# A change to a kernel

A Trainium2 kernel in raw Bass. Each change is traced through the code before it is run; then its result is given, and at the end why.

## The inputs

From the reference program:

~~~python
D_MODEL = 1024
BATCH = 1
SEQ = 256
DEPTH = 2
HEAD_DIM = 64
ROPE_DIM = HEAD_DIM // 4
ROPE_THETA = 500000.0
NORM_EPS = 1e-6
Q_BLOCK = 128
A_HEADS = D_MODEL // 128
A_WIDTH = A_HEADS * HEAD_DIM
A_PATTERNS = ((128, 1), (512, 4), (2048, 16))
B_WIDTH = D_MODEL - A_WIDTH
B_GROUP = 16
B_GROUPS = B_WIDTH // B_GROUP
B_STATE = 64
DT_MIN = 1e-3
DT_MAX = 1e-1
C_HEADS = D_MODEL // HEAD_DIM
C_NOPE = HEAD_DIM - ROPE_DIM
C_VDIM = HEAD_DIM
C_LATENT = D_MODEL // 4
IDX_HEADS = 8
IDX_DIM = 64
TOPK_MAX = 256
C_SPLITS = (C_HEADS * ROPE_DIM, C_HEADS * C_NOPE, C_LATENT, ROPE_DIM, IDX_HEADS * IDX_DIM, IDX_DIM)
C_IN = sum(C_SPLITS) + IDX_HEADS
FF_DENSE = ((8 * D_MODEL // 3 + 127) // 128) * 128
N_EXPERTS = 8
TOP_K_EXPERTS = 2
FF_EXPERT = 7 * D_MODEL // 2
kernel_name = 'hybrid_dilated_s5_dsa_moe_adaln'
~~~

The reference program's inputs, by name, type and shape:

~~~text
x: float32 [1, 256, 1024]
c: float32 [1, 1024]
w_ada: float32 [2, 1024, 6144]
b_ada: float32 [2, 6144]
g_mix: float32 [2, 1024]
g_ffn: float32 [2, 1024]
g_final: float32 [1024]
e_w_in: float32 [1, 1024, 2048]
e_w_out: float32 [1, 1024, 1024]
s5_a_re: float32 [1, 32, 64]
s5_a_im: float32 [1, 32, 64]
s5_log_dt: float32 [1, 32]
s5_b_re: float32 [1, 32, 64, 16]
s5_b_im: float32 [1, 32, 64, 16]
s5_c_re: float32 [1, 32, 16, 64]
s5_c_im: float32 [1, 32, 16, 64]
s5_d: float32 [1, 32, 16]
s5_w_glu: float32 [1, 512, 512]
s5_b_glu: float32 [1, 512]
ff_w_gate: float32 [1, 1024, 2816]
ff_w_up: float32 [1, 1024, 2816]
ff_w_down: float32 [1, 2816, 1024]
o_w_in: float32 [1, 1024, 1880]
o_w_out: float32 [1, 1024, 1024]
mla_g_kv: float32 [1, 256]
mla_w_uk: float32 [1, 256, 16, 48]
mla_w_uv: float32 [1, 256, 16, 64]
moe_w_router: float32 [1, 1024, 8]
moe_b_router: float32 [1, 8]
moe_w_gate: float32 [1, 8, 1024, 3584]
moe_w_up: float32 [1, 8, 1024, 3584]
moe_w_down: float32 [1, 8, 3584, 1024]
~~~

## The kernel

This version passes the check below. Parts that the changes do not touch are left out, as marked.

~~~python
import numpy as np
from contextlib import ExitStack
import concourse.bass as bass
from concourse import mybir
F32 = mybir.dt.float32
F32R = mybir.dt.float32r
U32 = mybir.dt.uint32
I32 = mybir.dt.int32
ALU = mybir.AluOpType
ACT = mybir.ActivationFunctionType
AX = mybir.AxisListType
P = 128
D = 1024
S = 256
NT = S // P
KD = D // P
EPS = 1e-6
HD = 64
ROPE = HD // 4
# ... lines 20 to 27 left out
LAT = D // 4
# ... lines 29 to 31 left out
FW = 512
# ... lines 33 to 35 left out
E = 8
# ... lines 37 to 39 left out
CHUNK, NB = 1024, 4
NCI = 4
NS0, NS1 = 5, 7
# ... lines 43 to 61 left out
C_HM = C_SIN + NT * HALF
# ... lines 63 to 90 left out
        self.nc, self.base, self.size = nc, base, size
# ... lines 92 to 102 left out
    def wait(self):
        if self.reg is None:
            self.eng.wait_ge(self.sem, self.n)
        else:
            self.eng.wait_ge(self.sem, self.reg * self.per + self.n)
# ... lines 108 to 114 left out
def trunk(nc, A, out):
    ctx = ExitStack()
    with ctx:
# ... lines 118 to 123 left out
        gate_row = sb("gate_row", [P, 2, D])
# ... lines 125 to 128 left out
        mod_a = sb("mod_a", [P, 2, KD])
        mod_b = sb("mod_b", [P, 2, KD])
        stat = sb("stat", [P, 32])
        eps = sb("eps", [P, 1])
# ... lines 133 to 139 left out
        AT_UT, AT_ADA, AT_WIDE, AT_WORK = 0, KD * S, KD * S + 6 * D, KD * S + 6 * D + 2 * SLOT
        WORK = 9600
        base = (nc.sbuf_base + 31) // 32 * 32
        arena = sb("arena", [P, AT_WORK + WORK])
        at = Places(nc, base, AT_WORK + WORK).at
        uT = at("uT", AT_UT, [P, KD, S])
# ... lines 146 to 149 left out
        w_hi = at("w_hi", AT_WIDE, [P, NB, CHUNK], F32R)
        w_lo = at("w_lo", AT_WIDE + NB * CHUNK, [P, NB, CHUNK], F32R)
        ps = [ctx.enter_context(nc.psum_tensor(f"ps{i}", [P, 512], F32)) for i in range(8)]
# ... lines 153 to 175 left out
        flat_uT = uT[:, :, :].rearrange("p a b -> p (a b)")
        rope_buf = work[:, WORK - 256:WORK].rearrange("p (a h d) -> p a h d", a=2, h=C_HEADS)
        W0 = Region(work, WORK - 256)
        hn = W0.take(NT, D)
# ... lines 180 to 188 left out
        WA = Region(ada, 6 * D)
# ... lines 190 to 193 left out
        catT = WA.take(KD, S)
# ... lines 195 to 224 left out
        x_in = sem("x_in")
# ... lines 226 to 236 left out
        late_in = sem("late_in")
        fill = [sem(f"slot{i}_filled") for i in range(NS1)]
        weights_used = sem("weights_used")
        ada_done = sem("ada_done")
        part_ready = sem("part_ready")
        hi_ready, lo_ready, chunk_done = sem("hi_ready"), sem("lo_ready"), sem("chunk_done")
# ... lines 243 to 245 left out
        mod_ready = sem("mod_ready")
        gate_ready = sem("gate_ready")
        h_ready = sem("h_ready")
        rms_ready = sem("rms_ready")
        hn_ready = sem("hn_ready")
        hnT_done = sem("hnT_done")
        uT_ready = sem("uT_ready")
        mix_out_done = sem("mix_out_done")
        out_stored = sem("out_stored")
        tables_ready = sem("tables_ready")
        y_final = sem("y_final")
# ... lines 257 to 268 left out
        router_done = sem("router_done")
# ... lines 270 to 279 left out
        x_hi_ready = sem("x_hi_ready")
        x_ready = sem("x_ready")
        midT_hi_ready = sem("midT_hi_ready")
        experts_done = sem("experts_done")
# ... lines 284 to 288 left out
        scatter_added = sem("scatter_added")
        eps_ready = sem("eps_ready")
        final_steps = sem("final_steps")
        stat_ready = sem("stat_ready")
        W1 = Region(work, WORK - 256)
        q_tok = W1.take(NT, C_HEADS, HD)
        ctxT = q_tok.rearrange("p t h d -> p (t h d)").rearrange("p (k s) -> p k s", k=KD)
        AT_X = AT_WORK + W1.at
        kcat = W1.take(NT, C_HEADS, HD)
        ckvT = W1.take(2, S)
        qiT = W1.take(4, S)
        kiT = W1.take(S)
        score = W1.take(KW)
        assert W1.at >= NT * D + 2 * KD * S
        x_hi = at("x_hi", AT_X, [P, KD, S], F32R)
        x_lo = at("x_lo", AT_X + KD * S, [P, KD, S], F32R)
        ckr = W1.take(NT, LAT + ROPE)
        q_i = W1.take(NT, IH, HD)
        k_iw = W1.take(NT, 2 * HD + IH)
        selneg = W1.take(KW)
        kr_t = W1.take(ROPE)
        top8 = W1.take(NT, 8)
        parts1 = ada[:, 0:4 * 512].rearrange("p (i n) -> p i n", i=4)
        parts2 = kcat.rearrange("p t h d -> p (t h d)")[:, 0:2 * 512].rearrange("p (i n) -> p i n", i=2)
        WA1 = Region(ada, 6 * D)
        qT1 = WA1.take(8, S)
        kT1 = WA1.take(8, S)
        v1 = WA1.take(NT, D)
        W2 = Region(work, WORK, NT * D + 2 * KD * S)
# ... lines 318 to 347 left out
        final_y = hn
# ... lines 349 to 366 left out
        n_item = [0]
# ... lines 368 to 373 left out
        def ada_item(layer, sec, half):
            a = sec * D + half * 512
            got = item(w_ada[layer, :, a:a + 512], KD, 512, "ada")
            ada_items.append((got, (layer * 6 + sec) * KD + half * 4))
        def e_in_item(i):
            return item(A["e_w_in"][0, :, i * 512:(i + 1) * 512], KD, 512, "weights")
        HALVES = [(sec, half) for sec in (0, 1, 3, 4, 2, 5) for half in range(2)]
        for sec, half in HALVES[:4]:
# ... lines 382 to 385 left out
        for sec, half in HALVES[4:]:
            ada_item(0, sec, half)
        e_out = [item(A["e_w_out"][0, :, i * 512:(i + 1) * 512], KD, 512, "weights") for i in range(2)]
        def ff_pieces(kind, b, slot, n=FW):
            if kind in ("gate", "up"):
                return [(block_ap(slot, KD, n), kp(A["ff_w_" + kind][0])[:, :, bass.ds(b * FW, n)])]
            return [(block_ap(slot, n // P, D), kp(A["ff_w_down"][0, bass.ds(b * FW, n), :]))]
        FFK = ("gate", "down", "up")
        ff_slot = {k: (n_item[0] + j) % NS0 for j, k in enumerate(("gate", "up", "down"))}
        n_item[0] += 3
        def ff_static(kinds, b, n=FW):
            return {k: push(ff_slot[k], ff_pieces(k, b, ff_slot[k], n), "split") for k in kinds}
        ff_first = ff_static(("gate", "up"), 0)
        for sec, half in HALVES[:2]:
            ada_item(1, sec, half)
        static_before = list(stream)
        ff_fill1 = {k: fills[ff_slot[k]] for k in FFK}
        ff_last1 = {k: last[ff_slot[k]] for k in FFK}
        ff_chunks1 = users["split"]
        ff_chunk = {k: NCI * j for j, k in enumerate(FFK)}
# ... lines 406 to 413 left out
        for sec, half in HALVES[2:4]:
            ada_item(1, sec, half)
        o_cols = [(0, 256), (256, 384), (640, 384), (1024, 272), (1296, 512), (1808, 72)]
        o_in = [item(A["o_w_in"][0, :, a:a + n], KD, n, "split") for a, n in o_cols]
# ... lines 418 to 423 left out
        for sec, half in ((2, 0), (2, 1), (3, 0), (3, 1), (4, 0), (4, 1), (5, 0), (5, 1)):
            ada_item(1, sec, half)
        o_out = [item(A["o_w_out"][0, :, i * 512:(i + 1) * 512], KD, 512, "weights") for i in range(2)]
# ... lines 427 to 449 left out
        out_tok = out.rearrange("o (t p) d -> p (o t) d", p=P)
# ... lines 451 to 494 left out
        def _(sp):
# ... lines 496 to 557 left out
            sp.wait_ge(tables_ready, 1)
            with sp.If(sp.value_load(job_tab[0:1, 2 * E:2 * E + 1], min_val=0, max_val=E) > 0):
                with sp.Fori(0, E) as e:
                    n_e = sp.value_load(job_tab[0:1, bass.ds(e, 1)], min_val=0, max_val=S)
                    with sp.If(n_e > OVER):
                        job = sp.value_load(job_tab[0:1, bass.ds(e + E, 1)], min_val=E, max_val=2 * E)
# ... lines 564 to 572 stand in the diff
            par = lambda i: s5_p[:, i, :]
            def mul(o, a, b):
                step.wait()
                return step(nc.gpsimd.tensor_tensor(o, a, b, ALU.mult))
            def add(o, a, b):
# ... lines 578 to 635 left out
            pool.wait_ge(h_ready, 12)
            pool.dma_start(gate_row[:, 0, :], A["g_final"].unsqueeze(0).broadcast_to([P, D])).then_inc(late_in, 16)
        @block.tensor
        def _(pe):
            mm = nc.tensor.matmul
# ... lines 641 to 647 stand in the diff
                mm(o, xh, wl, start=False, stop=False)
                return mm(o, xl, wh, start=False, stop=stop)
            def tr(o, i):
                n = i.shape[0]
                return nc.tensor.transpose(o, i, ident[0:n, 0:n])
# ... lines 653 to 661 left out
            def matvec(i, bank):
                (ap, got), row = ada_items[i]
                arrived(got)
                for k in range(KD):
                    j = 32 * (k % 4)
                    w = mm(ps[bank][j:j + 32, :], c_col[:, k:k + 1].broadcast_to([P, 32]), ap[:, k, :],
                           start=k < 4, stop=False, tile_position=(0, j))
                    if k == 0:
                        release(w)
                for q in range(4):
                    j = 32 * q
                    w = mm(ps[bank][j:j + 32, q * P:(q + 1) * P], ident[0:BROWS, row + q:row + q + 1].broadcast_to([BROWS, 32]),
                           bias_rows[0:BROWS, :], start=False, stop=True, tile_position=(0, j))
                w.then_inc(ada_done, 1)
            def columns_of(i, part, bank, c):
                pe.wait_ge(part_ready, i + 1)
                for q in range(4):
                    w = mm(ps[bank][:, c + q:c + q + 1], part[:, q * P:(q + 1) * P], sel_col, start=True, stop=True)
                return w
# ... lines 681 to 712 stand in the diff
                for t in range(NT):
# ... lines 714 to 744 left out
            pe.wait_ge(eps_ready, 1)
            mm(ps[6][:, 0:G_S5], row_one, row_dt, start=True, stop=True).then_inc(dt_ready, 1)
            pe.wait_ge(cols_ready, 1)
            pe.wait_ge(bias_in, 16)
            pe.wait_ge(consts_in, 16)
# ... lines 750 to 756 stand in the diff
            matvec(3, 7)
            columns_of(2, parts0[:, 2, :], 4, 8)
            columns_of(3, parts0[:, 3, :], 4, 12).then_inc(mod_summed, 1)
            pe.wait_ge(part_ready, 4)
            s5_transposes()
            pe.wait_ge(uT_ready, 8)
            def s_proj(c):
                ap, got = e_in[3]
# ... lines 765 to 867 left out
            for pair in range(A_HEADS // 2):
# ... lines 869 to 876 left out
                for hh in (a, a + 1):
# ... lines 878 to 880 left out
                    else:
                        pe.wait_ge(part_ready, 4 + hh)
# ... lines 883 to 911 stand in the diff
                    for j, k in enumerate(ks):
                        w = mm3(o, xh(k, t), xl(k, t), rhs(w_hi, c, j), rhs(w_lo, c, j),
                                first and j == 0, final and j == len(ks) - 1)
                w.then_inc(chunk_done, 1)
            def halves(n):
# ... lines 917 to 928 stand in the diff
                    for i in range(n // P):
                        w = tr(ps[2 + t][:, i * P:(i + 1) * P], mid[:, t, i * P:(i + 1) * P])
# ... lines 931 to 950 left out
            def ff_block(i, first, n=FW):
# ... lines 952 to 956 left out
# ... lines 957 to 988 stand in the diff
# ... lines 989 to 1058 left out
            for pair in range(C_HEADS // 2):
# ... lines 1060 to 1068 left out
                ada_step(pair)
# ... lines 1070 to 1086 stand in the diff
            mm(ps[5][:, E:2 * E], tri, member(1), start=True, stop=False)
            mm(ps[5][:, E:2 * E], ones, member(0), start=False, stop=True)
            mm(ps[5][:, 2 * E:3 * E], ones, member(0), start=True, stop=False)
            mm(ps[5][:, 2 * E:3 * E], ones, member(1), start=False, stop=True).then_inc(pos_done, 1)
# ... lines 1091 to 1110 left out
                def project(kind, b, bank):
                    for c in range(NCI):
                        chunk_mm(chunks(kind, b) + c, c, [ps[bank][:, :]], eh, el, (2 * c, 2 * c + 1), halves(512), 512,
                                 c == 0, c == NCI - 1)
# ... lines 1115 to 1177 left out
        def _(act):
# ... lines 1179 to 1224 left out
            def s5_weights():
                for i, (dst, scale) in enumerate(((s5_bT[:, 0], 1.0), (s5_bT[:, 1], 1.0), (s5_cT[:, 0], 1.0),
                                                  (s5_cT[:, 1], -1.0), (s5_cT[:, 2], -1.0))):
                    bank = ps[(5, 6, 7, 7, 4)[i]]
                    act.wait_ge(s5_padT, (1, 2, 3, 3, 4)[i])
                    fn(dst, bank[:, :].rearrange("p (t q) -> p t q", t=4), ACT.Copy, scale=scale).then_inc(s5_wT_ready, 1)
            def part_out(i, part, bank, summed=0):
                act.wait_ge(ada_done, i + 1)
                if summed:
                    act.wait_ge(mod_summed, summed)
                fn(part, ps[bank][:, :], ACT.Copy).then_inc(part_ready, 1)
# ... lines 1236 to 1267 stand in the diff
                w = w_hi[0:n, c, 0:src.free_size()]
                fn(w, src, ACT.Copy).then_inc(hi_ready, 1)
            def arrived(slot, value):
                act.wait_ge(fill[slot], value)
# ... lines 1272 to 1291 left out
            def probsT_out(n):
# ... lines 1293 to 1295 left out
                fn(pT[:, n % 2, :], ps[2 + n % 2][:, 0:KW], ACT.Copy).then_inc(pT_ready, 1)
            norm_stats(0)
            for i in range(2):
                part_out(i, parts0[:, i, :], 4 + i)
# ... lines 1300 to 1306 stand in the diff
                act.wait_ge(proj_done, 1 + i)
                fn(s_inT[:, 2 * i:2 * i + 2, :], ps[2 + i][:, :].rearrange("p (c s) -> p c s", c=2), ACT.Copy).then_inc(vs_ready, 1)
# ... lines 1309 to 1364 left out
            def ff_block(i, w=FW):
# ... lines 1366 to 1369 left out
                item_high(q + NCI, *v("down"), moe_chunk)
# ... lines 1371 to 1392 stand in the diff
                if j in (1, 2):
                    act.wait_ge(chunk_done, proj_end(j))
                    for t in range(NT):
                        fn(q_tok[:, t, 8 * j - 8:8 * j, ROPE:], heads(ps[2 * j + t][:, 0:384], 8), ACT.Copy).then_inc(nope_done, 1)
# ... lines 1397 to 1400 left out
                if j == 4:
                    act.wait_ge(chunk_done, proj_end(j))
                    for t in range(NT):
                        fn(q_i[:, t, :, ROPE:], heads(ps[t][:, :], 8)[:, :, ROPE:], ACT.Copy).then_inc(nope_done, 1)
            for j in range(6):
                q, (slot, value, _) = o_in[j][1][2], o_in[j][1]
                chunk = ff_chunk_of(o_cols[j][1])
# ... lines 1408 to 1421 stand in the diff
                act.wait_ge(kv_done, i + 1)
                fn(kcat[:, t, 8 * half:8 * half + 8, ROPE:], heads(ps[4 + i][:, 0:384], 8), ACT.Copy).then_inc(kn_ready, 1)
            for i in range(2):
                act.wait_ge(idxT_done, i + 1)
                fn(qiT[:, 2 * i:2 * i + 2, :], ps[4 + i][:, :].rearrange("p (c s) -> p c s", c=2), ACT.Copy).then_inc(idxT_ready, 1)
# ... lines 1427 to 1438 left out
            for pair in range(C_HEADS // 2):
# ... lines 1440 to 1449 left out
                    exps(n + 3, True)
# ... lines 1451 to 1458 stand in the diff
            UF = FB * NT
            def slots_in(g):
                for i in range(2):
                    act.wait_ge(gather_done, g * 2 + (i + 1))
                    for k in range(4 * i, 4 * i + 4):
                        w = fn(x_e[:, k, :], ps[6 + i][:, (k % 4) * P:(k % 4 + 1) * P], ACT.Identity, scale=mod_a[:, 1, k:k + 1],
                               bias=mod_b[:, 1, k:k + 1])
# ... lines 1466 to 1530 left out
        def _(dve):
# ... lines 1532 to 1534 left out
            def chained(ins):
                step(ins)
                step.wait()
            V.memset(row_one, 1.0)
            V.memset(eps[:, :], EPS).then_inc(eps_ready, 1)
            def columns(i, layer, summed, bank):
                dve.wait_ge(mod_summed, summed)
                m = ps[bank][:, 0:2 * KD].rearrange("p (a k) -> p a k", a=2)
                step(V.tensor_copy(mod_b[:, i, :], m[:, 0, :]))
                V.scalar_tensor_tensor(mod_a[:, i, :], m[:, 1, :], 1.0, g_col[:, 2 * i + layer, :], ALU.add,
                                       ALU.mult).then_inc(mod_ready, 1)
            def low(q, c, src, n=P):
                dve.wait_ge(hi_ready, q + 1)
                f = src.free_size()
                V.tensor_tensor(w_lo[0:n, c, 0:f], src, w_hi[0:n, c, 0:f].bitcast(F32), ALU.subtract).then_inc(lo_ready, 1)
# ... lines 1550 to 1575 stand in the diff
                step(V.tensor_tensor(a, x1, cos(t, n), ALU.mult))
# ... lines 1577 to 1595 left out
            def weights_sum(n, l1):
# ... lines 1597 to 1599 left out
                if not l1:
                    for t in range(NT):
                        x = sm[:, q, KOFF[t]:KOFF[t] + KEYS[t]]
                        c = cst[:, C_CNT + KOFF[t]:C_CNT + KOFF[t] + KEYS[t]]
                        step(V.tensor_tensor_reduce(out=x, in0=x, in1=c, scale=1.0, scalar=0.0, op0=ALU.mult, op1=ALU.add,
# ... lines 1605 to 1623 stand in the diff
            chained(V.tensor_tensor(par(ANG), par(LI), par(DT), ALU.mult))
            V.tensor_scalar(par(KK), par(ANG), 1 / (2 * np.pi), ROUND, ALU.mult, ALU.add).then_inc(s5_x, 1)
# ... lines 1626 to 1640 left out
            def level(n):
# ... lines 1642 to 1650 left out
                chained(V.tensor_tensor(c1, c0, er, ALU.mult))
# ... lines 1652 to 1658 stand in the diff
                w = V.tensor_tensor(s1, s1, t, ALU.add)
# ... lines 1660 to 1670 left out
            for o, a, b, c, d, last_op in ((FR, NR, LR, AI, LI, ALU.add), (FI, AI, LR, NR, LI, ALU.subtract)):
# ... lines 1672 to 1677 left out
                else:
# ... lines 1679 to 1685 stand in the diff
                dve.wait_ge(nope_done, i + 1)
# ... lines 1687 to 1727 left out
            for pair in range(A_HEADS // 2):
# ... lines 1729 to 1734 left out
                for c in ((), (0, 1), (2, 3), ())[pair]:
# ... lines 1736 to 1738 left out
                    chained(V.reciprocal(t, t))
# ... lines 1740 to 1750 stand in the diff
                for t in range(NT):
# ... lines 1752 to 1770 left out
            mids((FB - 1) * NT, ff_last["down"][2], FL)
# ... lines 1772 to 1780 stand in the diff
                if j == 0:
                    for t in range(NT):
                        dve.wait_ge(chunk_done, proj_end(0))
# ... lines 1784 to 1790 left out
            for j in range(6):
                q, slot = o_in[j][1][2], o_in[j][1][0]
                chunk = ff_chunk_of(o_cols[j][1])
# ... lines 1794 to 1806 stand in the diff
                kk = k_iw[:, t, :]
# ... lines 1808 to 1854 left out
            for pair in range(C_HEADS // 2):
# ... lines 1856 to 1858 left out
                if pair + 1 < C_HEADS // 2:
                    mask_max(n + 2, selneg)
# ... lines 1861 to 1871 stand in the diff
            step(V.memset(possel[:, :, E:E + 1], -1.0))
            step(V.memset(comb[:, :, E:E + 1], 0.0))
            step.wait()
# ... lines 1875 to 1992 left out
            def scattered(job, t, half, bank):
                dve.wait_ge(scatter_done, job * 4 + (2 * t + half + 1))
                y = h[:, t, half * 512:(half + 1) * 512]
                V.tensor_tensor(y, y, ps[bank][:, :], ALU.add).then_inc(scatter_added, 1)
# ... lines 1997 to 2018 left out
            n_jobs = n_over + E
            for half in range(2):
# ... lines 2021 to 2037 stand in the diff
# ... lines 2038 to 2056 left out
~~~

## The check

Each version is built for the chip and then run in the instruction-level simulator with its race detector on. The run must end, and the outputs must be finite and agree with the reference within bounds. A version can fail by a data race, a semaphore race, a deadlock, NaN or inf, wrong values, a read of memory that it has not written, or a refusal by the build. The simulator fills memory that was never written with NaN and refuses most reads of bytes that still belong to an earlier tile.

## Change 1, to the kernel above

~~~diff
--- before.py
+++ after.py
@@ -564,9 +564,10 @@
                         for m in range(NI):
                             moe_wait(m, job)
                             moe_load(m, e)
-            sp.wait_ge(y_final, 2)
-            sp.dma_start(out_tok, final_y).then_inc(out_stored, 16)
-            sp.wait_ge(out_stored, 16)
+            for t in range(NT):
+                sp.wait_ge(y_final, t + 1)
+                sp.dma_start(out_tok[:, t, :], final_y[:, t, :]).then_inc(out_stored, 16)
+            sp.wait_ge(out_stored, 16 * NT)
         @block.gpsimd
         def _(pool):
             step = Steps(pool, pool_steps)
@@ -641,7 +642,7 @@
             pending = [False]
             def release(w):
                 if pending[0]:
-                    w.then_inc(weights_used, 1)
+                    w.then_inc(weights_used, int(pending[0]))
                     pending[0] = False
             def mm3(o, xh, xl, wh, wl, start, stop):
                 mm(o, xh, wh, start=start, stop=False)
@@ -681,32 +682,15 @@
             def gate_of(i, part, bank):
                 pe.wait_ge(part_ready, i + 1)
                 mm(ps[bank][:, :], sel_col.broadcast_to([P, P]), part, start=True, stop=True).then_inc(mod_summed, 1)
-            def norm(n):
-                for t in range(NT):
-                    pe.wait_ge(hn_ready, NT * n + t + 1)
-                    for k in range(KD):
-                        c = (k % 2) * S + t * P
-                        w = tr(ps[k // 2][:, c:c + P], hn[:, t, k * P:(k + 1) * P])
-                        if t == 0 and k == 0:
-                            release(w)
-                        if t == NT - 1 and k % 2:
-                            w.then_inc(hnT_done, 1)
+            def norm(n, t, base=0):
+                pe.wait_ge(hn_ready, NT * n + t + 1)
+                for k in range(KD):
+                    c = (k % 2) * S + t * P
+                    w = tr(ps[base + k // 2][:, c:c + P], hn[:, t, k * P:(k + 1) * P])
+                    if k % 2:
+                        w.then_inc(hnT_done, 1)
             def arrived(got):
                 pe.wait_ge(fill[got[0]], got[1])
-            def project(w_item, n, banks, xT, waits=(), last_sem=None):
-                ap, got = w_item
-                arrived(got)
-                for t in range(NT):
-                    if waits:
-                        pe.wait_ge(*waits[t])
-                    for k in range(KD):
-                        w = mm(ps[banks[t]][:, 0:n], xT[:, k, t * P:(t + 1) * P], ap[:, k, 0:n],
-                               start=k == 0, stop=k == KD - 1)
-                        if t == 0 and k == 0 and pending[0]:
-                            w.then_inc(weights_used, 1)
-                            pending[0] = False
-                    w.then_inc(last_sem, 1)
-                pending[0] = True
             def scores_pair(n, qT_, kT_, pair, first=False):
                 if not first:
                     pe.wait_ge(max_ready, n)
@@ -750,7 +734,8 @@
             matvec(0, 4)
             matvec(1, 5)
             columns_of(0, parts0[:, 0, :], 4, 0)
-            norm(0)
+            norm(0, 0)
+            norm(0, 1)
             pe.wait_ge(s5_dt, 1)
             matvec(2, 6)
             columns_of(1, parts0[:, 1, :], 4, 4)
@@ -883,29 +868,33 @@
                     matvec(4 + hh, 6)
                     if hh == a and pair:
                         ada_step(a - 1)
-            def e_out_part(n, ks):
+            def e_out_part(n, t, ks):
                 ap, got = e_out[n]
                 arrived(got)
-                for t in range(NT):
-                    for k in ks:
-                        w = mm(ps[2 * n + t][:, :], catT[:, k, t * P:(t + 1) * P], ap[:, k, :], start=k == 4, stop=k == 3)
-                        if t == 0 and k == ks[0]:
-                            release(w)
-                    if 3 in ks:
-                        w.then_inc(mix_out_done, 1)
+                for k in ks:
+                    w = mm(ps[2 * n + t][:, :], catT[:, k, t * P:(t + 1) * P], ap[:, k, :], start=k == 4, stop=k == 3)
+                    if k == ks[0]:
+                        release(w)
+                if 3 in ks:
+                    w.then_inc(mix_out_done, 1)
             ada_step(A_HEADS - 2)
             pe.wait_ge(max_ready, A_HEADS)
             pe.wait_ge(glu_ready, 4)
-            e_out_part(0, (4, 5, 6, 7))
+            for t in range(NT):
+                e_out_part(0, t, (4, 5, 6, 7))
             weigh_pair(A_HEADS - 2, v_tok, A_HEADS // 2 - 1, 0)
             ada_step(A_HEADS - 1)
-            e_out_part(1, (4, 5, 6, 7))
+            for t in range(NT):
+                e_out_part(1, t, (4, 5, 6, 7))
             pe.wait_ge(cat_ready, 4)
-            e_out_part(0, (0, 1, 2, 3))
-            pending[0] = True
-            e_out_part(1, (0, 1, 2, 3))
-            pending[0] = True
-            norm(1)
+            pe.wait_ge(gate_ready, 4)
+            e_out_part(0, 0, (0, 1, 2, 3))
+            e_out_part(1, 0, (0, 1, 2, 3))
+            e_out_part(0, 1, (0, 1, 2, 3))
+            norm(1, 0, 4)
+            e_out_part(1, 1, (0, 1, 2, 3))
+            pending[0] = 2
+            matvec(12, 2)
             def chunk_mm(q, c, outs, xh, xl, ks, rhs, n, first, final, signal=True):
                 pe.wait_ge(lo_ready, q + 1)
                 for t, o in enumerate(outs):
@@ -917,12 +906,21 @@
                 return lambda buf, c, j: buf[:, c, j * n:(j + 1) * n]
             xh = lambda k, t: x_hi[:, k, t * P:(t + 1) * P]
             xl = lambda k, t: x_lo[:, k, t * P:(t + 1) * P]
-            def rows(q, banks, n, chunks, norm_n=None):
+            def rows(q, banks, n, chunks):
                 for c in chunks:
-                    if norm_n is not None:
-                        pe.wait_ge(x_ready, KD * norm_n + 2 * c + 2)
                     chunk_mm(q + c, c, [ps[i][:, 0:n] for i in banks], xh, xl, (2 * c, 2 * c + 1), halves(n), n,
                              c == 0, c == NCI - 1)
+            def rows_of(q, bank, n, t, norm_n):
+                for c in range(NCI):
+                    pe.wait_ge(lo_ready, q + c + 1)
+                    if c % 2 == 0:
+                        pe.wait_ge(x_ready, 4 * (norm_n - 1) + 2 * t + c // 2 + 1)
+                    for j in range(2):
+                        k = 2 * c + j
+                        w = mm3(ps[bank][:, 0:n], xh(k, t), xl(k, t), halves(n)(w_hi, c, j), halves(n)(w_lo, c, j),
+                                k == 0, k == KD - 1)
+                    if t == NT - 1:
+                        w.then_inc(chunk_done, 1)
             def ff_T(u0, n=FW):
                 for t in range(NT):
                     pe.wait_ge(mid_ready, u0 + t + 1)
@@ -957,32 +955,39 @@
                 rows(q, (0, 1), n, (2, 3))
                 ff_down(q + NCI, u0, first)
                 rows(q + 2 * NCI, (2, 3), n, range(NCI))
-            rows(ff_first["gate"][2], (0, 1), FW, range(NCI), 0)
+            rows_of(ff_first["gate"][2], 0, FW, 0, 1)
+            norm(1, 1, 4)
+            matvec(13, 3)
+            rows_of(ff_first["gate"][2], 1, FW, 1, 1)
+            pe.wait_ge(part_ready, 14)
             rows(ff_first["up"][2], (2, 3), FW, range(NCI))
             ff_block(0, True)
             with pe.Fori(1, FB - 2) as i:
                 ff_block(i, False)
             ff_block(FB - 2, False, FL)
             pe.wait_ge(silu_done, FB * NT)
-            matvec(12, 0)
-            matvec(13, 1)
+            matvec(14, 0)
+            matvec(15, 1)
             ff_T((FB - 1) * NT, FL)
             ff_down_last(ff_last["down"][2], (FB - 1) * NT)
-            pe.wait_ge(part_ready, 14)
-            matvec(14, 0)
-            matvec(15, 1)
-            pe.wait_ge(h_ready, 8)
+            pe.wait_ge(part_ready, 16)
             for i in range(4):
-                w = columns_of(12 + i, parts1[:, i, :], 4, 4 * i)
+                w = columns_of(12 + i, parts1[:, i, :], 2, 4 * i)
             w.then_inc(mod_summed, 1)
-            norm(2)
-            pe.wait_ge(mod_ready, 3)
+            norm(2, 0, 4)
+            norm(2, 1, 4)
             for j, banks in enumerate(((0, 1), (2, 3), (4, 5), (6, 7), (0, 1), (2, 3))):
                 if j == 4:
                     pe.wait_ge(rope_done, 6)
                 if j == 5:
                     pe.wait_ge(nope_done, 6)
-                rows(o_in[j][1][2], banks, o_cols[j][1], range(NCI), 1 if j == 0 else None)
+                if j == 0:
+                    for t in range(NT):
+                        rows_of(o_in[0][1][2], banks[t], o_cols[0][1], t, 2)
+                else:
+                    if j == 1:
+                        pe.wait_ge(mod_ready, 3)
+                    rows(o_in[j][1][2], banks, o_cols[j][1], range(NCI))
             pe.wait_ge(nope_done, 8)
             for t in range(NT):
                 pe.wait_ge(ckv_ready, t + 1)
@@ -1070,17 +1075,30 @@
                 probsT(n + 1)
             weigh_pair(A_HEADS + C_HEADS - 2, v1, C_HEADS // 2 - 1, 4)
             pe.wait_ge(cat_ready, 12)
-            for n in range(2):
-                project(o_out[n], 512, (4 + 2 * n, 5 + 2 * n), ctxT, (), mix_out_done)
-            norm(3)
-            pe.wait_ge(uT_ready, 32)
-            pe.wait_ge(late_in, 16 * 2)
-            for t in range(NT):
+            def o_out_part(n, t):
+                ap, got = o_out[n]
+                arrived(got)
+                for k in range(KD):
+                    w = mm(ps[4 + 2 * n + t][:, :], ctxT[:, k, t * P:(t + 1) * P], ap[:, k, :], start=k == 0, stop=k == KD - 1)
+                w.then_inc(mix_out_done, 1)
+            def router(t):
+                pe.wait_ge(uT_ready, 40 + KD * (t + 1))
                 for k in range(KD):
                     w = mm(ps[4][:, t * E:(t + 1) * E], uT[:, k, t * P:(t + 1) * P], w_r[:, k, :],
                            start=k == 0, stop=k == KD - 1)
                     release(w)
-            w.then_inc(router_done, 1)
+                return w
+            pe.wait_ge(gate_ready, 6)
+            o_out_part(0, 0)
+            o_out_part(1, 0)
+            o_out_part(0, 1)
+            norm(3, 0)
+            o_out_part(1, 1)
+            pending[0] = 2
+            norm(3, 1)
+            pe.wait_ge(late_in, 16 * 2)
+            router(0)
+            router(1).then_inc(router_done, 1)
             pe.wait_ge(member_ready, 1)
             member = lambda t: rt[:, t, 16:24]
             mm(ps[5][:, 0:E], tri, member(0), start=True, stop=True)
@@ -1236,32 +1254,37 @@
             def gate_out(row, half, bank, summed):
                 act.wait_ge(mod_summed, summed)
                 fn(gate_row[:, row, half * 512:(half + 1) * 512], ps[bank][:, :], ACT.Copy).then_inc(gate_ready, 1)
-            def rms(src, junk, width, n):
+            def rms(src, junk, width, t):
+                step(fn(junk, src, ACT.Square, accum_out=stat[:, t:t + 1]))
+                step.wait()
+                fn(stat[:, 2 + t:3 + t], stat[:, t:t + 1], ACT.Sqrt, bias=eps[:, 0:1], scale=1.0 / width).then_inc(rms_ready, 1)
+            def roots():
+                fn(stat[:, 30:31], eps[:, 0:1], ACT.Sqrt)
+            def norm_stats(n):
                 for t in range(NT):
-                    w = fn(junk(t), src(t), ACT.Square, accum_out=stat[:, t:t + 1])
-                    step(w)
-                step.wait()
-                fn(stat[:, 2:4], stat[:, 0:2], ACT.Sqrt, bias=eps[:, 0:1], scale=1.0 / width).then_inc(rms_ready, 1)
-            def norm_stats(n):
-                if n == 0:
-                    act.wait_ge(x_in, 16)
-                elif n < 4:
-                    act.wait_ge(h_ready, 4 * n)
-                else:
-                    act.wait_ge(experts_done, 1)
-                act.wait_ge(eps_ready, 1)
-                rms(lambda t: h[:, t, :], lambda t: hn[:, t, :], D, n)
-            def norm_out(n):
+                    if n == 0:
+                        act.wait_ge(x_in, 16)
+                    elif n < 4:
+                        act.wait_ge(h_ready, 4 * (n - 1) + 2 * t + 2)
+                    else:
+                        act.wait_ge(experts_done, t + 1)
+                    if n:
+                        act.wait_ge(hn_ready, NT * n - NT + t + 1)
+                    rms(h[:, t, :], hn[:, t, :], D, t)
+            def norm_out(n, t, base=0, cols=P):
                 m = n % 2
                 act.wait_ge(mod_ready, n + 1)
                 for k in (0, 1, 4, 5):
-                    act.wait_ge(hnT_done, 4 * n + k // 2 + 1)
-                    fn(uT[:, k, :], ps[k // 2][:, (k % 2) * S:(k % 2 + 1) * S], ACT.Identity, scale=mod_a[:, m, k:k + 1],
-                       bias=mod_b[:, m, k:k + 1]).then_inc(uT_ready, 1)
-            def norm_hi(n):
-                for k in range(KD):
-                    act.wait_ge(uT_ready, KD * n + k + 1)
-                    fn(x_hi[:, k, :], uT[:, k, :], ACT.Copy).then_inc(x_hi_ready, 1)
+                    act.wait_ge(hnT_done, 8 * n + 4 * t + k // 2 + 1)
+                    c = (k % 2) * S + (t + 1) * P
+                    fn(uT[:, k, (t + 1) * P - cols:(t + 1) * P], ps[base + k // 2][:, c - cols:c], ACT.Identity,
+                       scale=mod_a[:, m, k:k + 1], bias=mod_b[:, m, k:k + 1]).then_inc(uT_ready, 1)
+            def norm_hi(n, t):
+                norm_out(n, t, 4)
+                act.wait_ge(uT_ready, KD * (2 * n + t))
+                for half in range(2):
+                    ks, ts = slice(4 * half, 4 * half + 4), slice(t * P, (t + 1) * P)
+                    fn(x_hi[:, ks, ts], uT[:, ks, ts], ACT.Copy).then_inc(x_hi_ready, 1)
             def high(q, c, src, n=P):
                 if not isinstance(q, int) or q >= NB:
                     act.wait_ge(chunk_done, q + 1 - NB)
@@ -1300,7 +1323,7 @@
             pads()
             for i in range(2, 4):
                 part_out(i, parts0[:, i, :], 4 + i)
-            norm_out(0)
+            norm_out(0, 1, 0, S)
             s5_weights()
             act.wait_ge(s5_pads, 8)
             for i in range(2):
@@ -1371,22 +1394,26 @@
                 act.wait_ge(chunk_done, q + NCI)
                 silus(i * NT + NT, w)
                 item_high(q + 2 * NCI, *v("up"), ff_chunk_of(w))
-            norm_stats(1)
-            act.wait_ge(h_ready, 4)
             item_high(ff_first["gate"][2], *ff_first["gate"][:2], ff_chunk_of(FW))
-            norm_hi(1)
+            roots()
+            for t in range(NT):
+                act.wait_ge(h_ready, 2 * t + 2)
+                rms(h[:, t, :], hn[:, t, :], D, t)
+                if t:
+                    part_out(12, parts1[:, 0, :], 2)
+                norm_hi(1, t)
+            part_out(13, parts1[:, 1, :], 3)
             item_high(ff_first["up"][2], *ff_first["up"][:2], ff_chunk_of(FW))
             act.wait_ge(chunk_done, NCI)
             silus(0)
             with act.Fori(0, FB - 2) as i:
                 ff_block(i)
             ff_block(FB - 2, FL)
-            part_out(12, parts1[:, 0, :], 0)
-            part_out(13, parts1[:, 1, :], 1)
+            part_out(14, parts1[:, 2, :], 0)
+            part_out(15, parts1[:, 3, :], 1)
             midT_high((FB - 1) * NT, FL)
             item_high(ff_last["down"][2], *ff_last["down"][:2], ff_half_chunk)
-            part_out(14, parts1[:, 2, :], 0)
-            part_out(15, parts1[:, 3, :], 1)
+            roots()
             norm_stats(2)
             proj_end = lambda j: o_in[j][1][2] + NCI
             def evac(j):
@@ -1408,14 +1435,15 @@
                 item_high(q, slot, value, chunk, (0, 1))
                 if j == 0:
                     item_high(q, slot, value, chunk, (2, 3))
-                    norm_hi(2)
+                    for t in range(NT):
+                        norm_hi(2, t)
                 else:
                     evac(j - 1)
                     item_high(q, slot, value, chunk, (2, 3))
             act.wait_ge(nope_done, 10)
-            act.wait_ge(x_ready, 2 * KD)
-            rms(lambda t: ckr[:, t, 0:LAT], lambda t: flat_uT[:, t * LAT:(t + 1) * LAT], LAT, 0)
-            step.wait()
+            act.wait_ge(x_ready, KD)
+            for t in range(NT):
+                rms(ckr[:, t, 0:LAT], flat_uT[:, t * LAT:(t + 1) * LAT], LAT, t)
             act.wait_ge(chunk_done, proj_end(5))
             for i in range(4):
                 t, half = i // 2, i % 2
@@ -1451,8 +1479,11 @@
                 if pair:
                     head_out(n - 1, ctxT, pair - 1)
             head_out(A_HEADS + C_HEADS - 1, ctxT, C_HEADS // 2 - 1)
-            norm_stats(3)
-            norm_out(3)
+            roots()
+            for t in range(NT):
+                act.wait_ge(h_ready, 8 + 2 * t + 2)
+                rms(h[:, t, :], hn[:, t, :], D, t)
+                norm_out(3, t)
             act.wait_ge(gap_ready, 1)
             fn(rt[:, :, 40:41], rt[:, :, 41:42], ACT.Exp).then_inc(gap_exp, 1)
             fn(stat[:, 30:31], eps[:, 0:1], ACT.Silu)
@@ -1550,26 +1581,25 @@
             def item_low(q, slot, chunk, chunks=range(NCI)):
                 for c in chunks:
                     low(q + c, c, *chunk(slot, c))
-            def norm_scale(n, count):
+            def rstd(t, count):
                 dve.wait_ge(rms_ready, count)
-                chained(V.reciprocal(stat[:, 4:6], stat[:, 2:4]))
-                for t in range(NT):
-                    V.tensor_scalar(hn[:, t, :], h[:, t, :], stat[:, 4 + t:5 + t], None, ALU.mult).then_inc(hn_ready, 1)
-            def norm_out(n):
+                return V.reciprocal(stat[:, 4 + t:5 + t], stat[:, 2 + t:3 + t])
+            def norm_scale(n, t, count):
+                chained(rstd(t, count))
+                V.tensor_scalar(hn[:, t, :], h[:, t, :], stat[:, 4 + t:5 + t], None, ALU.mult).then_inc(hn_ready, 1)
+            def norm_out(n, t, base=0, cols=P):
                 m = n % 2
                 for k in (2, 3, 6, 7):
-                    dve.wait_ge(hnT_done, 4 * n + k // 2 + 1)
-                    V.tensor_scalar(uT[:, k, :], ps[k // 2][:, (k % 2) * S:(k % 2 + 1) * S], mod_a[:, m, k:k + 1], mod_b[:, m, k:k + 1],
-                                    ALU.mult, ALU.add).then_inc(uT_ready, 1)
-            def norm_split(n):
-                m = n % 2
-                for k in range(KD):
-                    dve.wait_ge(hnT_done, 4 * n + k // 2 + 1)
-                    V.tensor_scalar(uT[:, k, :], ps[k // 2][:, (k % 2) * S:(k % 2 + 1) * S], mod_a[:, m, k:k + 1],
-                                    mod_b[:, m, k:k + 1], ALU.mult, ALU.add).then_inc(uT_ready, 1)
-                for k in range(KD):
-                    dve.wait_ge(x_hi_ready, KD * (n - 1) + k + 1)
-                    V.tensor_tensor(x_lo[:, k, :], uT[:, k, :], x_hi[:, k, :].bitcast(F32), ALU.subtract).then_inc(x_ready, 1)
+                    dve.wait_ge(hnT_done, 8 * n + 4 * t + k // 2 + 1)
+                    c = (k % 2) * S + (t + 1) * P
+                    V.tensor_scalar(uT[:, k, (t + 1) * P - cols:(t + 1) * P], ps[base + k // 2][:, c - cols:c],
+                                    mod_a[:, m, k:k + 1], mod_b[:, m, k:k + 1], ALU.mult, ALU.add).then_inc(uT_ready, 1)
+            def norm_split(n, t):
+                norm_out(n, t, 4)
+                for half in range(2):
+                    dve.wait_ge(x_hi_ready, 4 * (n - 1) + 2 * t + half + 1)
+                    ks, ts = slice(4 * half, 4 * half + 4), slice(t * P, (t + 1) * P)
+                    V.tensor_tensor(x_lo[:, ks, ts], uT[:, ks, ts], x_hi[:, ks, ts].bitcast(F32), ALU.subtract).then_inc(x_ready, 1)
             def rope(dst, src, t, n, sem_):
                 x1, x2 = src[:, :, 0:HALF], src[:, :, HALF:ROPE]
                 a, b = rope_buf[:, 0, 0:n, :], rope_buf[:, 1, 0:n, :]
@@ -1605,19 +1635,15 @@
                                                     accum_out=den[:, t:t + 1]))
                     step.wait()
                 V.reciprocal(rden, den).then_inc(rden_ready, 1)
-            def residual(gates, m, base, in0=None, bank=4):
+            def residual(t, gates, m, banks, base=None):
                 dve.wait_ge(gate_ready, gates)
-                for i in range(4):
-                    n, t = i // 2, i % 2
-                    if in0 is None:
-                        dve.wait_ge(mix_out_done, base + i + 1)
-                        y = ps[bank + 2 * n + t][:, :]
-                    else:
-                        y = in0(n, t)
-                    tmp = flat_uT[:, i * 512:(i + 1) * 512]
-                    chained(V.tensor_tensor(tmp, y, gate_row[:, m, n * 512:(n + 1) * 512], ALU.mult))
+                for n in range(2):
+                    if base is not None:
+                        dve.wait_ge(mix_out_done, base + 2 * t + n + 1)
+                    y = ps[banks[n]][:, :]
+                    chained(V.tensor_tensor(y, y, gate_row[:, m, n * 512:(n + 1) * 512], ALU.mult))
                     x = h[:, t, n * 512:(n + 1) * 512]
-                    V.tensor_tensor(x, x, tmp, ALU.add).then_inc(h_ready, 1)
+                    V.tensor_tensor(x, x, y, ALU.add).then_inc(h_ready, 1)
             dve.wait_ge(cols_ready, 1)
             dve.wait_ge(s5_dt, 1)
             step(V.tensor_tensor(par(X1), par(LR), par(DT), ALU.mult))
@@ -1652,7 +1678,7 @@
                 if n == NLEV - 1:
                     columns(0, 0, 1, 4)
                     dve.wait_ge(mod_ready, 1)
-                    norm_out(0)
+                    norm_out(0, 1, 0, S)
                 chained(V.tensor_tensor(c1, c1, t, ALU.subtract))
                 step(V.tensor_tensor(t, c0, ei, ALU.mult))
                 chained(V.tensor_tensor(s1, s0, er, ALU.mult))
@@ -1679,7 +1705,8 @@
                     w.then_inc(f_ready, 1)
             for n in range(3, 5):
                 level(n)
-            norm_scale(0, 1)
+            for t in range(NT):
+                norm_scale(0, t, t + 1)
             for n in range(5, NLEV):
                 level(n)
             def rope0(i):
@@ -1740,11 +1767,13 @@
                     V.tensor_tensor(catT[:, 4 + c, :], t, s5_y[:, c, :], ALU.mult).then_inc(glu_ready, 1)
                 if pair == 2:
                     columns(1, 0, 5, 7)
-            residual(4, 0, 0, None, 0)
-            norm_scale(1, 2)
-            dve.wait_ge(mod_ready, 2)
             item_low(ff_first["gate"][2], ff_first["gate"][0], ff_chunk_of(FW))
-            norm_split(1)
+            for t in range(NT):
+                residual(t, 4, 0, (t, 2 + t), 0)
+                dve.wait_ge(h_ready, 2 * t + 2)
+                norm_scale(1, t, 3 + t)
+                dve.wait_ge(mod_ready, 2)
+                norm_split(1, t)
             item_low(ff_first["up"][2], ff_first["up"][0], ff_chunk_of(FW))
             def mids(u0, q, w=FW):
                 dve.wait_ge(chunk_done, q)
@@ -1772,9 +1801,12 @@
             midT_low((FB - 1) * NT, FL)
             item_low(ff_last["down"][2], ff_last["down"][0], ff_half_chunk)
             dve.wait_ge(chunk_done, ff_last["down"][2] + NCI)
-            residual(4, 1, 0, lambda n, t: ps[4 + 2 * t + n][:, :])
-            columns(0, 1, 10, 4)
-            norm_scale(2, 3)
+            for t in range(NT):
+                residual(t, 4, 1, (4 + 2 * t, 5 + 2 * t))
+            for t in range(NT):
+                dve.wait_ge(h_ready, 4 + 2 * t + 2)
+                norm_scale(2, t, 5 + t)
+            columns(0, 1, 10, 2)
             dve.wait_ge(mod_ready, 3)
             proj_end = lambda j: o_in[j][1][2] + NCI
             def rope_out(j):
@@ -1794,13 +1826,13 @@
                 item_low(q, slot, chunk, (0, 1))
                 if j == 0:
                     item_low(q, slot, chunk, (2, 3))
-                    norm_split(2)
+                    for t in range(NT):
+                        norm_split(2, t)
                 else:
                     rope_out(j - 1)
                     item_low(q, slot, chunk, (2, 3))
-            dve.wait_ge(rms_ready, 4)
-            chained(V.reciprocal(stat[:, 4:6], stat[:, 2:4]))
-            for t in range(NT):
+            for t in range(NT):
+                chained(rstd(t, 7 + t))
                 V.tensor_scalar(ckr[:, t, 0:LAT], ckr[:, t, 0:LAT], stat[:, 4 + t:5 + t], None, ALU.mult).then_inc(ckv_ready, 1)
             for t in range(NT):
                 dve.wait_ge(chunk_done, proj_end(5))
@@ -1861,11 +1893,12 @@
                     mask_max(n + 3, selneg)
                 if pair == 6:
                     columns(1, 1, 16, 7)
-            residual(6, 0, 4)
-            norm_scale(3, 5)
-            dve.wait_ge(late_in, 16 * 2)
-            dve.wait_ge(mod_ready, 4)
-            norm_out(3)
+            for t in range(NT):
+                residual(t, 6, 0, (4 + t, 6 + t), 4)
+                dve.wait_ge(h_ready, 8 + 2 * t + 2)
+                norm_scale(3, t, 9 + t)
+                dve.wait_ge(mod_ready, 4)
+                norm_out(3, t)
             dve.wait_ge(router_done, 1)
             for t in range(NT):
                 step(V.tensor_tensor(lg[:, t, :], ps[4][:, t * E:(t + 1) * E], b_r[:, :], ALU.add))
@@ -2021,17 +2054,15 @@
                 y_out(n_jobs, half)
             for half in range(2):
                 y_low(n_jobs, half)
-            for half in range(2):
-                scattered(n_jobs, 0, half, 6 + half)
-            for half in range(2):
-                scattered(n_jobs, 1, half, 4 + half)
-            dve.wait_ge(scatter_added, n_jobs * 4 + 4)
-            V.memset(eps[:, :], EPS).then_inc(experts_done, 1)
-            dve.wait_ge(rms_ready, 6)
-            V.reciprocal(stat[:, 4:6], stat[:, 2:4]).then_inc(stat_ready, 1)
-            dve.wait_ge(stat_ready, 1)
+            for t in range(NT):
+                for half in range(2):
+                    scattered(n_jobs, t, half, (6, 4)[t] + half)
+                dve.wait_ge(scatter_added, n_jobs * 4 + 2 * t + 2)
+                V.memset(eps[:, :], EPS).then_inc(experts_done, 1)
             dve.wait_ge(late_in, 16 * 3)
             for t in range(NT):
+                rstd(t, 11 + t).then_inc(stat_ready, 1)
+                dve.wait_ge(stat_ready, t + 1)
                 V.scalar_tensor_tensor(final_y[:, t, :], h[:, t, :], stat[:, 4 + t:5 + t], gate_row[:, 0, :],
                                        ALU.mult, ALU.mult).then_inc(y_final, 1)
 _INS = ["x", "c", "w_ada", "b_ada", "g_mix", "g_ffn", "g_final", "e_w_in", "e_w_out", "s5_a_re", "s5_a_im",
~~~

### Trace

1. Hunks, in order.
- SP: `final_y` is stored per t, gated by `y_final` t+1; `out_stored` reaches 32.
- PE `release`: it increments `weights_used` by `int(pending[0])`.
- PE `norm(n, t, base)`: one t per call, no `release`, `hnT_done` +4 per t. `project` is removed.
- PE layer 0 output: `e_out_part` per t, banks 0–3; `norm(1, 0, 4)` in banks 4–7; `pending[0] = 2`; `matvec(12, 2)`.
- PE: `rows_of`; `matvec(13, 3)` before the FF; 14 and 15 later in banks 0 and 1; columns in bank 2.
- PE layer 1: `o_out_part`, `router(t)`.
- ACT: `rms` per t, `eps_ready` wait dropped, `roots`, `norm_out` and `norm_hi` per t; `item_high` of gate moved before the `h_ready` wait; `part_out(12)`, `part_out(13)` moved.
- DVE: `rstd`, `norm_scale`, `norm_split`, in-place PSUM `residual`; two `memset`s of `eps` at the end.

2. `rms_ready` now counts two per norm. Layer 0 gives 1, 2 and 3, 4; norm 2 gives 5, 6; `ckr` 7, 8; norm 3 gives 9, 10; the final one 11, 12. The DVE waits are t+1, 3+t, 5+t, 7+t, 9+t, 11+t. These agree.

3. `hnT_done`: four odd k per t, eight per norm, so 8n+4t+k//2+1 names the right transpose. For norm 0, the pair `norm_out(0, 1, 0, S)` waits 4+k//2+1, which covers both token tiles. `x_ready` and `x_hi_ready` rise two per t, four per norm; the totals of 4 and 8 match `x_ready, KD` before the `ckr` step.

4. `uT_ready`: norms 0, 1 and 2 give 8, then 16 and 16, so 40 before norm 3. `router(t)` waits 48 and 56. `norm_hi(n, t)` waits 8(2n+t): for n=1, t=0 that is 16, which is 8+8; for n=2, t=1 it is 40. These also agree.

5. `mix_out_done` order on PE is (0,0), (1,0), (0,1), (1,1). The residual for t=0 waits 1 and 2, and for t=1 waits 3 and 4. With banks `(t, 2 + t)` these are banks 0, 2, then 1, 3, the banks `ps[2 * n + t]` names. `V.tensor_tensor(y, y, gate_row...)` has one PSUM tensor input and fp32 output, which the Trainium skill's PSUM page allows for VectorE.

6. Is bank 2 free for `matvec(12, 2)`? PE passed `norm(1, 0, 4)`, which waits `hn_ready` 3, and DVE raises that after its residual of t=0 and its `h_ready` wait. Bank 3 for `matvec(13, 3)` follows `hn_ready` 4 likewise. The `up` rows into banks 2 and 3 wait `part_ready` 14, which ACT raises after evacuating both. Banks are ordered here.

7. Who now releases the two `e_out` weight slots? The old sequence set `pending[0] = True` after `e_out_part(0, ...)`; the next `e_out_part(1, ...)` released it, and `norm(1)` released the second on its first transpose. The new sequence is:
`e_out_part(1, 1, (0, 1, 2, 3))`, `pending[0] = 2`, `matvec(12, 2)`.
`norm` no longer calls `release`. The first `release` after the assignment is therefore inside `matvec(12, 2)`. No line is left out between them.

8. What does `matvec(12, 2)` need before that release? Its body is `(ap, got), row = ada_items[i]`, `arrived(got)`, then for k=0 `w = mm(...)`, `release(w)`. `arrived` is `pe.wait_ge(fill[got[0]], got[1])`. The +2 on `weights_used` thus happens only after ada item 12 has been loaded.

9. Which slot does ada item 12 use? `item` itself is left out, but the surrounding allocation is printed. Let n be the counter at `e_out`. `e_out` takes n and n+1. `ff_slot` takes `(n_item[0] + j) % NS0`, that is n+2, n+3, n+4 mod 5, and `n_item[0] += 3`. Then `for sec, half in HALVES[:2]: ada_item(1, sec, half)` makes items 12 and 13 at counters n+5 and n+6. With `NS0` = 5 these are n and n+1 mod 5: the slots of `e_out[0]` and `e_out[1]`.

10. Could another slot serve? Three of the five slots are held by gate, up and down through the FF loop, so 12 and 13, which the old code consumed only after that loop, need the other two. The five-slot ring is the reading consistent with the printed layout, though `item` and the SP wait cannot be read directly.

11. The `e_out` items are pushed with user `"weights"`, the only count for which `weights_used` stands. SP must not overwrite slot n before PE has finished with `e_out[0]`, so the load of item 12 waits for the increment from step 7. PE waits for that load in step 8 before it can issue the increment. This is a cycle: SP on `weights_used`, PE on `fill`.

12. Does an earlier increment help? The `if k == ks[0]: release(w)` calls in `e_out_part` can only release a pending earlier item; `pending[0]` is not set for `e_out` until the line before `matvec(12, 2)`. ACT then stops in `part_out(12, ...)` on `ada_done` 13, and DVE stops later in its chain.

13. Layer 1: after `o_out_part(1, 1)`, `pending[0] = 2` is met by `release(w)` in `router`, whose waits are `uT_ready` and `late_in`. No new `o_out`-slot load stands before it in the printed code.

14. `eps`: the last DVE loop but one does `V.memset(eps[:, :], EPS).then_inc(experts_done, 1)` for each t. ACT, on `experts_done` 1, runs Square and then Sqrt with `bias=eps[:, 0:1]` for t=0. DVE goes on to `scattered(n_jobs, 1, ...)` and the second memset without waiting on `rms_ready`; that wait comes afterwards in `rstd(t, 11 + t)`. Write and read are unordered, so this is a data race, far later. The dropped `eps_ready` wait before `norm_stats(0)` rests on left-out ACT lines and stays open.

15. Ranking: the PE/SP cycle at `matvec(12, 2)` holds on every schedule if the ring is as step 9 reads it, and comes before the FF of layer 0. The `eps` race lies at the end of the kernel and would be met only if the cycle were absent. The forecast is a deadlock, with a data race as the second possibility.

Verdict before the run: it deadlocks (chance of passing: 4 in 100).

### Result

The version deadlocked.

~~~text
DeadlockException: Deadlock detected!
simulate(): machine quiescent with 18 timeline(s) still parked — deadlock:
  core 0 I-113: parked on SemWait { wait: SyncWait { sync_type: semaphore, id: 123, ant_name: Some("weights_used"), wait_mode: sem_ge_imm, wait_value: Some(6), wait_reg: None }, receive_overhead_ns: 0 }
  core 0 I-1423: parked on SemWait { wait: SyncWait { sync_type: semaphore, id: 118, ant_name: Some("slot2_filled"), wait_mode: sem_ge_imm, wait_value: Some(80), wait_reg: None }, receive_overhead_ns: 12 }
  core 0 I-5137: parked on SemWait { wait: SyncWait { sync_type: semaphore, id: 124, ant_name: Some("ada_done"), wait_mode: sem_ge_imm, wait_value: Some(13), wait_reg: None }, receive_overhead_ns: 8 }
  core 0 I-7349: parked on SemWait { wait: SyncWait { sync_type: semaphore, id: 139, ant_name: Some("hnT_done"), wait_mode: sem_ge_imm, wait_value: Some(14), wait_reg: None }, receive_overhead_ns: 7 }
[cut]
~~~

## Trying a fix

Steps 7 to 11 hold: `slot2_filled` 80 and `weights_used` 6 wait on each other. A unit must precede `matvec(12, 2)`. Step 14's `eps` race remains. Likely also: `hn` and `ctxT`, first takes of `work`, overlap, so norm 3 of t=0 overwrites what `o_out_part(1, 1)` reads.

~~~diff
--- before.py
+++ after.py
@@ -892,7 +892,8 @@
             e_out_part(1, 0, (0, 1, 2, 3))
             e_out_part(0, 1, (0, 1, 2, 3))
+            pending[0] = True
             norm(1, 0, 4)
             e_out_part(1, 1, (0, 1, 2, 3))
-            pending[0] = 2
+            pending[0] = True
             matvec(12, 2)
             def chunk_mm(q, c, outs, xh, xl, ks, rhs, n, first, final, signal=True):
@@ -1093,7 +1094,7 @@
             o_out_part(1, 0)
             o_out_part(0, 1)
-            norm(3, 0)
             o_out_part(1, 1)
             pending[0] = 2
+            norm(3, 0)
             norm(3, 1)
             pe.wait_ge(late_in, 16 * 2)
@@ -1482,4 +1483,5 @@
             roots()
             for t in range(NT):
+                act.wait_ge(mix_out_done, 8)
                 act.wait_ge(h_ready, 8 + 2 * t + 2)
                 rms(h[:, t, :], hn[:, t, :], D, t)
@@ -2059,4 +2061,5 @@
                     scattered(n_jobs, t, half, (6, 4)[t] + half)
                 dve.wait_ge(scatter_added, n_jobs * 4 + 2 * t + 2)
+                dve.wait_ge(rms_ready, 10 + t)
                 V.memset(eps[:, :], EPS).then_inc(experts_done, 1)
             dve.wait_ge(late_in, 16 * 3)
~~~

`e_out_part(1, 1, ...)` now releases the first slot and `matvec(12, 2)` the second, so the total stays two. ACT writes `hn` for norm 3 only after `mix_out_done` 8, with all four output parts ahead of `norm(3, 0)`. The second `memset` waits for `rms_ready` 11, raised after the first root reads `eps`. Left-out buffers that share bytes with `parts1`, and the sources of `late_in`, are the remaining risk. Chance of passing: 72 in 100.

The patched version failed with a data race.

~~~text
PsumBankConflict: PSUM bank conflict (core 0): Activation READ(ps4) and the earlier PE WRITE(ps4) both use PSUM bank 4, partitions 0-31, and nothing orders them: the earlier instruction is PE instruction #1492 and engine Activation is only synchronized with PE instructions through #1484. Two engines may not access one 2048-byte PSUM bank within the same 32-partition quadrant at the same time, reads included and whether or not their bytes overlap (here partitions 0-127 on PE and 0-127 on Activation): the bank is one single-ported RAM per partition and the hardware does not arbitrate. On trn2 the NEFF runs to completion and NRT reports TRAINIUM_NC_ERROR_TYPE_PSUM_COLLISION (NRT_EXEC_COMPLETED_WITH_ERR, code 1004), a colliding read can return corrupted data and a colliding Activation or DVE write is mostly dropped; measured for every pairing of a PE write, an Activation read or write and a DVE read or write in one block, clean across quadrants and across banks. Order the two with a semaphore wait, or put them on different banks. (neuron-cc's scheduler fences such pairs, in a pass concou
~~~

### A second try, on top of the first

The deadlock is gone; a second fault that it hid shows. The message sets an Activation read of `ps4` against PE write #1492, with ACT synchronized only through #1484; its end is cut. The distance of eight fits norm 2. `norm(2, 0, 4)` and `norm(2, 1, 4)` stand back to back, each with eight transposes into banks 4 to 7. The second waits only for `hn_ready` 6, which DVE raises in its `norm_scale` loop, before `norm_split(2, 0)`. ACT reads bank 4 for t=0 after `hnT_done` 17 while t=1 is written there. Norm 1 and norm 3 are ordered: their second `hn_ready` follows both engines' reads of t=0. PE needs the same here. `uT_ready` 32, being 8 + 16 + 8, counts all eight of those reads.

~~~diff
--- before.py
+++ after.py
@@ -977,4 +977,5 @@
             w.then_inc(mod_summed, 1)
             norm(2, 0, 4)
+            pe.wait_ge(uT_ready, 32)
             norm(2, 1, 4)
             for j, banks in enumerate(((0, 1), (2, 3), (4, 5), (6, 7), (0, 1), (2, 3))):
~~~

Both engines raise `uT_ready` with each read of t=0, and no t=1 read can raise it earlier, since those need `norm(2, 1, 4)`. The new wait could deadlock only if the t=0 reads needed later PE work. They need `mod_ready` 3, summed earlier on PE, and four chunks of `o_in[0]`, which fit the four buffers. A further hidden conflict in layer 1 or at the end of the kernel remains possible. Chance of passing: 77 in 100.

The patched version passed the check.

The run confirms that the patches together pass; the hunks of the first patch were not tested one by one, and the patched version was not run on a chip. The last wait cures the bank conflict and gives up the overlap of `norm(2, 1, 4)` with the t=0 reads; calling it after the t=0 `rows_of`, whose wait for `x_ready` 6 follows both engines' t=0 reads, should also do, but was not run. The `hn` overlap guesses at left-out `Region`, and no run reported it; its two hunks give up `norm(3, 0)` before `o_out_part(1, 1)`.

## Why change 1 failed

The rule that decides the deadlock comes from the code: in one engine's program order, a wait must not stand ahead of an increment without which it cannot be met, directly or through another engine. Before the change, `e_out_part(1, ...)` and `norm(1)` carried the two releases, and neither waited for ada item 12 or 13. A chip would hang as well: the Trainium skill's hang page names unsatisfiable semaphore waits as a cause.

The second fault falls under the rule of the Trainium skill's PSUM page: two engines on one bank and quadrant need an order, even where their bytes differ. The old `norm` raised `hnT_done` only at t = NT - 1, so no reader entered a bank before both token tiles were written.

The trace in hindsight. The forecast was right, by the real cause. Steps 7 to 9 and 11 decided it.

Steps 9 to 11 rested on the left-out `item` and on SP's left-out waits; the parked waits agree with both readings, and `ada_done` 13 confirms step 12.

The trace did not follow norm 2, where its two calls to `norm` put PE and ACT on one bank; the deadlock hid that conflict. Step 14's `eps` race was never reported by a run: the first version stopped earlier, and the patched version has a wait before the second `memset`. The patched version passed without the dropped `eps_ready` wait, so its removal did no harm there.

To carry over. When a change moves the instruction that releases a buffer slot, find which new instruction carries the release and what it waits for; if it, or anything ahead of it on its engine, waits, directly or through another engine, for a later load into that same slot, one that itself waits for this release, the ring closes on itself. Reduce the slot counters modulo the ring size to see which loads those are. When a change lets readers start per tile, check also that the next tile's writes into the same PSUM bank and quadrant are ordered against those reads.
